# A change to a kernel

A Trainium2 kernel in Tile. Each change is traced through the code before it is run; then its result is given, and at the end why.

## The inputs

From the reference program:

~~~python
D_MODEL = 1024
BATCH = 1
SEQ = 2048
DEPTH = 1
D_DN = 512
DN_HEADS = 4
DN_HEAD_DIM = 128
CONV_WIDTH = 4
CHUNK = 64
D_ATT = 512
ATT_HEADS = 8
ATT_HEAD_DIM = 64
DILATED_PATTERNS = ((128, 1), (512, 4), (2048, 16))
N_BUCKETS = 32
MAX_DISTANCE = 2048
D_MIX = D_DN + D_ATT
D_IN = 4 * D_DN + 2 * DN_HEADS + 4 * D_ATT
EPS = 1e-6
kernel_name = "hybrid_deltanet_dilated_attention_layer"
_drawn_inputs = setup_inputs
def setup_inputs(seed: int = 0) -> dict:
    key = jax.random.key(seed)
    ks = jax.random.split(key, 11)
    x = jax.random.normal(ks[0], (BATCH, SEQ, D_MODEL), jnp.float32)
    norm_w = 1.0 + 0.1 * jax.random.normal(ks[1], (DEPTH, D_MODEL), jnp.float32)
    w_in = jax.random.normal(ks[2], (DEPTH, D_MODEL, D_IN), jnp.float32) * (D_MODEL ** -0.5)
    conv_w = jax.random.normal(ks[3], (DEPTH, CONV_WIDTH, 3 * D_DN), jnp.float32) * (CONV_WIDTH ** -0.5)
    a_log = jnp.log(jax.random.uniform(ks[4], (DEPTH, DN_HEADS), jnp.float32, minval=1.0, maxval=16.0))
    dt = jnp.exp(jax.random.uniform(ks[5], (DEPTH, DN_HEADS), jnp.float32,
                                    minval=math.log(1e-3), maxval=math.log(1e-1)))
    dt_bias = dt + jnp.log(-jnp.expm1(-dt))
    dn_norm_w = 1.0 + 0.1 * jax.random.normal(ks[6], (DEPTH, DN_HEAD_DIM), jnp.float32)
    q_norm_w = 1.0 + 0.1 * jax.random.normal(ks[7], (DEPTH, ATT_HEAD_DIM), jnp.float32)
    k_norm_w = 1.0 + 0.1 * jax.random.normal(ks[8], (DEPTH, ATT_HEAD_DIM), jnp.float32)
    rel_bias = 0.5 * jax.random.normal(ks[9], (ATT_HEADS, N_BUCKETS), jnp.float32)
    w_out = jax.random.normal(ks[10], (DEPTH, D_MIX, D_MODEL), jnp.float32) * (D_MIX ** -0.5)
    return {"x": x, "norm_w": norm_w, "w_in": w_in, "conv_w": conv_w, "a_log": a_log,
            "dt_bias": dt_bias, "dn_norm_w": dn_norm_w, "q_norm_w": q_norm_w,
            "k_norm_w": k_norm_w, "rel_bias": rel_bias, "w_out": w_out}
def setup_inputs(seed=0):
    import zlib
    import numpy as np
    out = dict(_drawn_inputs(seed))
    spreads = {}
    factors = {'q_norm_w': 8.0, 'k_norm_w': 8.0}
    for name, (base, spread) in spreads.items():
        noise = np.random.default_rng([zlib.crc32(name.encode()), seed]).standard_normal(out[name].shape)
        drawn = base * np.exp(spread * noise) if base else spread * noise
        out[name] = __import__('jax').numpy.asarray(drawn.astype(out[name].dtype))
    for name, factor in factors.items():
        out[name] = (out[name] * factor).astype(out[name].dtype)
    return out
~~~

## The kernel

This version passes the check below. Parts that the changes do not touch are left out, as marked.

~~~python
import math
from contextlib import ExitStack
import numpy as np
import concourse.bass as bass
import concourse.tile as tile
from concourse import mybir
F32 = mybir.dt.float32
F32R = mybir.dt.float32r
AF = mybir.ActivationFunctionType
ALU = mybir.AluOpType
AX = mybir.AxisListType
PSUM = bass.MemoryType.PSUM
DRAM = bass.MemoryType.DRAM
P = 128
S = 2048
D = 1024
KT = 8
NT = 16
EPS = 1e-6
NEG = -1.0e30
CH = 64
PR1A = (400000, 420000)
PE1A = 300000
PRINV = (440000, 760000)
PGATE = 1900000
PRPREP = 1200000
PROUT = 1000000
PJB = 2
SC1 = 3
QB, POB, FBB, PRB = 2, 2, 2, 3
CPE = ((0, 0, 0), (1, 1, 1))
EVE = (1, 1, 1)
PATT0 = 2400000
PSPLIT = 1950000
PATTERNS = ((128, 1), (512, 4), (2048, 16))
N_BUCKETS = 32
MAX_DISTANCE = 2048
# ... lines 38 to 48 left out
    id64 = (q == j)
    return np.concatenate([np.asarray(a, np.float32) for a in (ident, mneg, id64, tri, strict, even, odd)], 1)
def t5_bucket(dist):
    max_exact = N_BUCKETS // 2
    d = np.maximum(dist, 1).astype(np.float64)
    large = max_exact + (np.log(d / max_exact) / math.log(MAX_DISTANCE / max_exact)
                         * (N_BUCKETS - max_exact)).astype(np.int32)
    large = np.minimum(large, N_BUCKETS - 1)
    return np.where(dist < max_exact, dist, large).astype(np.int32)
def make_onehot():
    oh = np.zeros((N_BUCKETS + 1, 3, 256), np.float32)
    step = 191 - np.arange(256)
    ok = (step >= 0) & (step <= 128)
    for p, (_, r) in enumerate(PATTERNS):
        b = t5_bucket(np.clip(step, 0, 128) * r)
        oh[b[ok], p, np.nonzero(ok)[0]] = 1.0
        oh[N_BUCKETS, p, ~ok] = NEG
    return oh.reshape(N_BUCKETS + 1, 768)
def dap(t, off, dims):
    return bass.AP(tensor=t.tensor, offset=t.offset + off, ap=[list(d) for d in dims])
def hybrid(tc, xT, x, norm_w, w_in, conv_w, a_log, dt_bias, dn_norm_w, q_norm_w, k_norm_w,
# ... lines 70 to 72 left out
    def pool(name, bufs=1, side="left", space=None):
        g = tc.tile_pool(name=name, bufs=bufs, side=side, space=space) if space is not None else \
            tc.tile_pool(name=name, bufs=bufs, side=side)
        p = g.__enter__()
        opened.append(g)
        return p, g
    def close(g):
        opened.remove(g)
        g.__exit__(None, None, None)
    dma = nc.sync.dma_start
    dr, _ = pool("dr", space=DRAM)
    qkvT_d = [[dr.tile([P, 32, 2, CH], F32, name=f"cv{w}{p}") for p in range(2)] for w in range(3)]
    zs_d = dr.tile([S, 512], F32, name="zs_d")
    gate_d = [dr.tile([P, S], F32, name=f"gate{p}") for p in range(4)]
    rows_d = dr.tile([4, 4, S], F32, name="rows_d")
    rstd_d = dr.tile([1, S], F32, name="rstd_d")
    A_d = [dr.tile([2, 16, P, CH], F32, name=f"A{i}") for i in range(2)]
    Es_d = [dr.tile([2, 16, P, CH], F32, name=f"Es{i}") for i in range(2)]
    D0_d = [dr.tile([64, 32, 32], F32, name=f"D0{i}") for i in range(2)]
    qkT_d = [[dr.tile([P, S], F32, name=f"qk{w}{p}") for p in range(4)] for w in range(2)]
    v_d = dr.tile([S, 512], F32, name="v_d")
    y_d = dr.tile([S, 512], F32, name="y_d")
    bs_d = dr.tile([8, 3, 64 * 256], F32, name="bs_d")
    ml_d = [[dr.tile([2, 96, CH], F32, name=f"ml{h}{p}") for p in range(4)] for h in range(2)]
    F_d = [[dr.tile([3, 2, 1024], F32, name=f"F{h}{p}") for p in range(4)] for h in range(2)]
    mx_d = dr.tile([4, P, S], F32, name="mx_d")
    acc_d = dr.tile([S, D], F32, name="acc_d")
    cst, _ = pool("cst")
    cs = cst.tile([P, P + 2 * CH], F32, name="cs")
    ident, mneg, id64 = cs[:, :P], cs[:, P:P + CH], cs[:, P + CH:P + 2 * CH]
    nw = cst.tile([P, KT], F32, name="nw")
    cw = cst.tile([P, 12, 4], F32, name="cw")
    rstd = cst.tile([P, NT], F32, name="rstd")
    mhalf = cst.tile([P, 4], F32, name="mhalf")
    nc.vector.memset(mhalf, -0.5)
    phalf = cst.tile([P, 4], F32, name="phalf")
    nc.vector.memset(phalf, 0.5)
    ba = cst.tile([P, 8, NT], F32, name="ba")
    egl = [cst.tile([P, 64], F32, name=f"egl{i}") for i in range(2)]
    gc_u = cst.tile([P, 64], F32, name="gc_u")
    negc_u = cst.tile([P, 64], F32, name="negc_u")
    etl_u = cst.tile([P, 64], F32, name="etl_u")
    beta_u = cst.tile([P, 64], F32, name="beta_u")
    qw = cst.tile([P, 2], F32, name="qw")
    rs2 = cst.tile([P, NT], F32, name="rs2")
    ssqk = cst.tile([P, 64], F32, name="ssqk")
    sA_u = cst.tile([P, 64], F32, name="sA_u")
    ssqq = cst.tile([P, 64], F32, name="ssqq")
    ssqo = cst.tile([P, 64], F32, name="ssqo")
    xp0, xp0_g = pool("xp0", side="right")
    xp1, xp1_g = pool("xp1", side="left")
    xh, xl = {}, {}
    def alloc_x(tb, p_):
        xh[tb] = p_.tile([P, KT, 512], F32R, name=f"xh{tb % 2}")
        xl[tb] = p_.tile([P, KT, 512], F32R, name=f"xl{tb % 2}")
    for tb in range(4):
        alloc_x(tb, xp0 if tb < 2 else xp1)
    wp, wp_g = pool("wp", side="right")
    psA, psA_g = pool("psA", side="right", space=PSUM)
    def load_w(c0, n, eng, alt=None):
        ws = []
        for hf in range(2):
            raw = wp.tile([P, 4, 260], F32, name="wraw", bufs=2)
            dma(raw[:, :, :n], dap(w_in, hf * 512 * 4104 + c0, [[4104, P], [128 * 4104, 4], [1, n]]))
            if alt is not None and hf:
                wh = alt.tile([P, 4, 260], F32R, name="whz")
                wl = alt.tile([P, 4, 260], F32R, name="wlz")
            else:
                wh = wp.tile([P, 4, 260], F32R, name="wh", bufs=3)
                wl = wp.tile([P, 4, 260], F32R, name="wl", bufs=3)
            nc.scalar.activation(wh[:, :, :n], raw[:, :, :n], AF.Copy)
            eng.tensor_tensor(wl[:, :, :n], raw[:, :, :n], wh[:, :, :n].bitcast(F32), op=ALU.subtract)
            ws += [(wh, wl, k) for k in range(4)]
        return ws
    def proj_tok(ps, ws, tt, n):
        tb, o = divmod(tt, 4)
        for kt in range(KT):
            wh, wl, k = ws[kt]
            sh = xh[tb][:, kt, o * P:(o + 1) * P]
            sl = xl[tb][:, kt, o * P:(o + 1) * P]
            nc.tensor.matmul(ps[:, :n], sh, wh[:, k, :n], start=kt == 0, stop=False)
            nc.tensor.matmul(ps[:, :n], sh, wl[:, k, :n], start=False, stop=False)
            nc.tensor.matmul(ps[:, :n], sl, wh[:, k, :n], start=False, stop=kt == KT - 1)
    def proj_ch(ps, ws, c, tb):
        for kt in range(KT):
            wh, wl, k = ws[kt]
            nc.tensor.matmul(ps, wh[:, k, c * P:(c + 1) * P], xh[tb][:, kt, :], start=kt == 0, stop=False)
            nc.tensor.matmul(ps, wh[:, k, c * P:(c + 1) * P], xl[tb][:, kt, :], start=False, stop=False)
            nc.tensor.matmul(ps, wl[:, k, c * P:(c + 1) * P], xh[tb][:, kt, :], start=False, stop=kt == KT - 1)
    sp0, sp0_g = pool("sp0")
    dma(nw, norm_w)
    dnw_b = sp0.tile([P, P], F32, name="dnw_b")
    wz = [load_w(1536, 260, nc.vector), load_w(1796, 260, nc.vector, sp0)]
    nw_b = nw[:, :, None].to_broadcast([P, KT, P])
    def split_x(tt, p_, bufs):
        tb, o = divmod(tt, 4)
        xr = p_.tile([P, 1024], F32, name="big", bufs=bufs).rearrange("p (k c) -> p k c", k=KT)
        dma(xr, dap(xT, tt * P, [[S, P], [128 * S, KT], [1, P]]))
        nc.vector.tensor_tensor(xr, xr, nw_b, op=ALU.mult)
        hs = xh[tb][:, :, o * P:(o + 1) * P]
        nc.scalar.activation(hs, xr, AF.Copy)
        nc.vector.tensor_tensor(xl[tb][:, :, o * P:(o + 1) * P], xr, hs.bitcast(F32), op=ALU.subtract)
    for tt in range(NT):
        split_x(tt, sp0, 2)
        xn = sp0.tile([P, D], F32, name="xn", bufs=2)
        dma(xn, x[tt * P:(tt + 1) * P, :])
        ssq = sp0.tile([P, 1], F32, name="ssq", bufs=2)
        nc.scalar.activation(xn, xn, AF.Square, accum_out=ssq)
        nc.vector.tensor_scalar(ssq, ssq, 1.0 / D, EPS, op0=ALU.mult, op1=ALU.add)
        nc.gpsimd.tensor_tensor(rstd[:, tt:tt + 1], ssq, mhalf[:, :1], op=ALU.pow)
        zt = sp0.tile([P, 512], F32, name="zt", bufs=2)
        for b in range(2):
            ps = psA.tile([P, 512], F32, name="pj", bufs=PJB)
            proj_tok(ps, wz[b], tt, 260)
            n = 260 if b == 0 else 252
            if tt == 0 and b == 0:
                dma(dnw_b, dap(dn_norm_w, 0, [[0, P], [1, P]]))
                dma(cw, conv_w)
                dma(cs, consts[:, :P + 2 * CH])
                for w, src in enumerate((q_norm_w, k_norm_w)):
                    for s_ in range(2):
                        dma(qw[s_ * CH:(s_ + 1) * CH, w:w + 1], dap(src, 0, [[1, CH], [1, 1]]))
                nc.vector.tensor_scalar(qw[:, 0:1], qw[:, 0:1], 0.125, None, op0=ALU.mult)
            nc.scalar.activation(zt[:, b * 260:b * 260 + n], ps[:, :n], AF.Silu, scale=rstd[:, tt:tt + 1])
            if b:
                nc.vector.tensor_scalar(ba[:, :, tt], ps[:, 252:260], rstd[:, tt:tt + 1], None, op0=ALU.mult)
        nc.gpsimd.tensor_tensor(zt.rearrange("p (h d) -> p h d", h=4), zt.rearrange("p (h d) -> p h d", h=4),
                                dnw_b[:, None, :].to_broadcast([P, 4, P]), op=ALU.mult)
        dma(zs_d[tt * P:(tt + 1) * P, :], zt)
    rb = sp0.tile([N_BUCKETS + 1, 8], F32, name="rb")
    nc.vector.memset(rb, 1.0)
    dma(rb[:N_BUCKETS, :], rel_bias)
    oh = sp0.tile([N_BUCKETS + 1, 768], F32, name="oh")
    dma(oh, onehot)
    bv = sp0.tile([8, 3, 256], F32, name="bv")
    for i in range(2):
        pb = psA.tile([P, 512], F32, name="pm", bufs=1)
        n = 512 - 256 * i
        nc.tensor.matmul(pb[:8, :n], rb, oh[:, i * 512:i * 512 + n], start=True, stop=True)
        nc.vector.tensor_copy(bv.rearrange("p a b -> p (a b)")[:, i * 512:i * 512 + n], pb[:8, :n])
    for i in range(3):
        dma(dap(bs_d, i * 64 * 256, [[3 * 64 * 256, 8], [256, 64], [1, 256]]),
            bv[:, i, None, :].to_broadcast([8, 64, 256]))
    pr = psA.tile([P, 512], F32, name="pm", bufs=1)
    nc.tensor.transpose(pr[:NT, :P], rstd, ident)
    rr = sp0.tile([NT, P], F32, name="rr")
    nc.vector.tensor_copy(rr, pr[:NT, :P])
    dma(dap(rstd_d, 0, [[P, NT], [1, P]]), rr)
    close(sp0_g)
    spc, spc_g = pool("spc")
    rstd_b = spc.tile([P, S], F32, name="rstd_b")
    dma(rstd_b, dap(rstd_d, 0, [[0, P], [1, S]]))
    sp1, sp1_g = pool("sp1")
    msk = sp1.tile([P, 4, P], F32, name="msk")
    dma(msk.rearrange("p a b -> p (a b)"), consts[:, P + 2 * CH:])
    def small(name):
        return sp1.tile([P, 64], F32, name=name)
    bt = ba[:, 0:4, :].rearrange("p h t -> p (h t)")
    at = ba[:, 4:8, :]
    be = small("be")
    nc.scalar.activation(be, bt, AF.Exp, scale=-1.0)
    nc.vector.tensor_scalar(be, be, 1.0, None, op0=ALU.add)
    nc.vector.reciprocal(be, be)
    dtb = sp1.tile([P, 4], F32, name="dtb")
    dma(dtb, dap(dt_bias, 0, [[0, P], [1, 4]]))
    ea = sp1.tile([P, 4], F32, name="ea")
    dma(ea, dap(a_log, 0, [[0, P], [1, 4]]))
    nc.scalar.activation(ea, ea, AF.Exp)
    t_, mt, e_, d_, w_, w2, pl, g_ = (small(n) for n in ("t_", "mt", "e_", "d_", "w_", "w2", "pl", "g_"))
# ... lines 242 to 247 left out
    nc.vector.tensor_tensor(w_, e_, d_, op=ALU.mult)
    nc.vector.tensor_tensor(w2, w_, w_, op=ALU.mult)
# ... lines 250 to 252 left out
    nc.vector.scalar_tensor_tensor(pl, pl, 1.0, w_, op0=ALU.add, op1=ALU.mult)
# ... lines 254 to 257 left out
    pg = psA.tile([P, 512], F32, name="pm", bufs=1)
    for k in range(4):
        nc.tensor.matmul(pg[:, k * 64:(k + 1) * 64], msk[:, k], g_, start=True, stop=True)
    gct = sp1.tile([P, 2, 64], F32, name="gct")
# ... lines 262 to 264 left out
    pt_ = psA.tile([P, 512], F32, name="pm", bufs=1)
    for k, src in enumerate((gct[:, 0], gct[:, 1], be)):
        nc.tensor.transpose(pt_[:64, k * P:(k + 1) * P], src, ident)
    rw = sp1.tile([64, 4, P], F32, name="rw")
# ... lines 269 to 271 left out
    ul = sp1.tile([64, 3, P], F32, name="ul")
    for pair in range(2):
# ... lines 274 to 276 left out
    pu = psA.tile([P, 512], F32, name="pm", bufs=1)
# ... lines 278 to 287 left out
    def conv_proj(w, pair):
        ws = load_w(w * 512 + pair * 256, 256, nc.gpsimd)
        for c in range(2):
            ct = w * 4 + pair * 2 + c
            prev = None
            for tb in range(4):
                ps = psA.tile([P, 512], F32, name="pj", bufs=PJB)
                proj_ch(ps, ws, c, tb)
                u = spc.tile([P, 3 + 512], F32, name="cu", bufs=2)
# ... lines 297 to 302 left out
                y = spc.tile([P, 512], F32, name="cy", bufs=3)
# ... lines 304 to 309 left out
    def gate_proj(tbs, p_, rs):
        for g2 in range(2):
            ws = load_w(3592 + g2 * 256, 256, nc.gpsimd)
            for c in range(2):
                for i, tb in enumerate(tbs):
                    ps = psA.tile([P, 512], F32, name="pj", bufs=PJB)
                    proj_ch(ps, ws, c, tb)
                    y = p_.tile([P, 512], F32, name="cy", bufs=3)
                    nc.vector.tensor_tensor(y, ps, rs[:, i * 512:(i + 1) * 512], op=ALU.mult)
                    nc.scalar.activation(y, y, AF.Silu)
                    dma(gate_d[g2 * 2 + c][:, tb * 512:(tb + 1) * 512], y)
    for pair in range(2):
        conv_proj(1, pair)
    psD, psD_g = pool("psD", space=PSUM)
    def stage1a(pair, c0):
        hf, cc = divmod(c0, 16)
        u0 = pair * 32 + c0
        kT = mid.tile([P, 4, 2, CH], F32, name="kT1", bufs=1)
        dma(kT, qkvT_d[1][pair][:, c0:c0 + 4])
        gcr = mid.tile([P, 4 * CH], F32, name="t0", bufs=2)
        for s_ in range(2):
            dma(gcr[s_ * CH:(s_ + 1) * CH, :],
                dap(rows_d, (2 * pair + s_) * S + c0 * CH, [[0, CH], [1, 256]]))
        kk = psD.tile([P, 4, CH], F32, name="A", bufs=2)
# ... lines 334 to 339 left out
        a4 = mid.tile([P, 4 * CH], F32, name="t1", bufs=2).rearrange("p (u i) -> p u i", u=4)
        E = mid.tile([P, 4 * CH], F32, name="t2", bufs=3).rearrange("p (u i) -> p u i", u=4)
# ... lines 342 to 352 left out
        nc.vector.tensor_tensor(a4, kk, E, op=ALU.mult)
# ... lines 354 to 356 left out
    def inverse(hf):
        L = mid.tile([P, 1024], F32, name="big", bufs=3).rearrange("p (a b) -> p a b", a=32)
        Tt = mid.tile([P, 1024], F32, name="big", bufs=3).rearrange("p (a b) -> p a b", a=32)
        pr_ = mid.tile([P, 1024], F32, name="big", bufs=3).rearrange("p (a b) -> p a b", a=32)
# ... lines 361 to 369 left out
        D0 = pr_
# ... lines 371 to 374 left out
    for hf in range(2):
# ... lines 376 to 383 left out
        for pair in range(2):
            conv_proj(w, pair)
    gate_proj((2, 3), spc, rstd_b[:, 1024:])
    close(spc_g)
    close(xp1_g)
    dn, dn_g = pool("dn")
    sg, sg_g = pool("sg", side="right")
    rs0 = sg.tile([P, 1024], F32, name="rs0")
    dma(rs0, dap(rstd_d, 0, [[0, P], [1, 1024]]))
    tc.cur_priority = PGATE
    gate_proj((0, 1), sg, rs0)
    close(sg_g)
    def stage2(pair, c0):
        hf, cc = divmod(c0, 16)
        u0 = pair * 32 + c0
        m0 = pair * 32 + cc * 2
        g = {}
        kT = dn.tile([P, 4, 2, CH], F32, name="kT", bufs=3)
        qT = dn.tile([P, 4, 2, CH], F32, name="qT", bufs=2)
        vT = dn.tile([P, 4, 2, CH], F32, name="vT", bufs=1)
        dma(kT, qkvT_d[1][pair][:, c0:c0 + 4])
        dma(qT, qkvT_d[0][pair][:, c0:c0 + 4])
        dma(vT, qkvT_d[2][pair][:, c0:c0 + 4])
        Qd = dn.tile([P, 4, 2, CH], F32, name="Qd", bufs=3)
        for s_ in range(2):
            dma(Qd[:, :, s_], dap(rows_d, (12 + 2 * pair + s_) * S + c0 * CH, [[0, P], [CH, 4], [1, CH]]))
        nc.gpsimd.tensor_tensor(Qd, Qd, qT, op=ALU.mult)
        E = dn.tile([P, 4, CH], F32, name="E2", bufs=2)
        dma(E, Es_d[hf][pair, cc:cc + 4].rearrange("u p i -> p u i"))
        TT = dn.tile([P, 4, CH], F32, name="TT", bufs=3)
        D0 = dn.tile([P, 4, 32], F32, name="D0t", bufs=2)
        Xs = dn.tile([P, 4, 32], F32, name="Xs", bufs=1)
        dma(TT, A_d[hf][pair, cc:cc + 4].rearrange("u p i -> p u i"))
        for s_ in range(2):
            a = s_ * CH
            dma(D0[a:a + 32], dap(D0_d[hf], (m0 + s_) * 1024, [[32, 32], [2048, 4], [1, 32]]))
        px = psD.tile([P, 2, 4, 32], F32, name="A", bufs=2)
        for u in range(4):
            for s_ in range(2):
                a, b = s_ * CH, s_ * CH + 32
                nc.tensor.matmul(px[b:b + 32, 0, u], TT[a:a + 32, u, 32:64], D0[a:a + 32, u], start=True, stop=True)
        for s_ in range(2):
            b = s_ * CH + 32
            nc.vector.tensor_copy(Xs[b:b + 32], px[b:b + 32, 0])
        for u in range(4):
            for s_ in range(2):
                a, b = s_ * CH, s_ * CH + 32
                nc.tensor.matmul(px[a:a + 32, 1, u], Xs[b:b + 32, u], TT[b:b + 32, u, 32:64], start=True, stop=True)
        for s_ in range(2):
            a = s_ * CH
            nc.scalar.mul(TT[a:a + 32, :, 32:64], px[a:a + 32, 1], -1.0)
        pq = psD.tile([P, 2, 4, CH], F32, name="A", bufs=2)
        for u in range(4):
            for s_ in range(2):
                a = s_ * CH
                kc, qc = kT[:, u, s_], qT[:, u, s_]
                nc.tensor.matmul(pq[a:a + CH, 0, u], kc, qc, start=True, stop=True)
                nc.tensor.matmul(pq[a:a + CH, 1, u], qc, qc, start=True, stop=True)
        at_ = dn.tile([P, 4, CH], F32, name="at_", bufs=3)
        nc.vector.tensor_tensor(at_, pq[:, 0], E, op=ALU.mult)
        for u in range(4):
            nc.vector.tensor_tensor_reduce(out=E[:, u], in0=pq[:, 1, u], in1=id64, scale=1.0, scalar=0.0,
                                           op0=ALU.mult, op1=ALU.add, accum_out=ssqq[:, u0 + u:u0 + u + 1])
        sk = dn.tile([P, 2, 4], F32, name="sk", bufs=2)
        nc.vector.tensor_tensor(sk[:, 0], sA_u[:, u0:u0 + 4], etl_u[:, u0:u0 + 4], op=ALU.mult)
        nc.vector.tensor_scalar(sk[:, 1], ssqk[:, u0:u0 + 4], EPS, None, op0=ALU.add)
        nc.gpsimd.tensor_tensor(sk[:, 1], sk[:, 1], phalf[:, :4], op=ALU.pow)
        Ks = dn.tile([P, 4, P], F32, name="Ks", bufs=3)
        kV = dn.tile([P, 4, P], F32, name="kV", bufs=3)
        for w, (src, dst) in enumerate(((kT, Ks), (vT, kV))):
            tp = psD.tile([P, 4, P], F32, name="A", bufs=2)
            for u in range(4):
                nc.tensor.transpose(tp[:, u], src[:, u].rearrange("p s i -> p (s i)"), ident)
            if w == 0:
                nc.vector.tensor_tensor(dst, tp, sk[:, 0, :, None].to_broadcast([P, 4, P]), op=ALU.mult)
            else:
                for u in range(4):
                    nc.scalar.mul(dst[:, u], tp[:, u], sk[:, 1, u:u + 1])
        o4 = dn.tile([P, 4, P], F32, name="o4", bufs=2)
        return dict(kT=kT, Qd=Qd, TT=TT, at=at_, Ks=Ks, kV=kV, o4=o4)
    VNb = []
    for i in range(2):
        VNb.append([dn.tile([P, 2, P], F32, name=f"VN{i}{j}") for j in range(2)])
        for t in VNb[i]:
            nc.gpsimd.memset(t, 0.0)
    Sst = []
    for pair in range(2):
        s0 = dn.tile([P, 2, P], F32, name=f"S{pair}", bufs=2)
        nc.vector.memset(s0, 0.0)
        Sst.append(s0)
    def chain(pair, c, g):
        u = c % 4
        col = pair * 32 + c
        S0 = Sst[pair]
        pcs = psD.tile([P, 4, P], F32, name="C", bufs=2)
        pc, su = pcs[:, 0:2], pcs[:, 2:4]
        po = psD.tile([P, P], F32, name="O", bufs=1)
        for s_ in range(2):
            nc.tensor.matmul(pc[s_ * CH:(s_ + 1) * CH, 0], g["kT"][:, u, s_], S0[:, s_], start=True, stop=True)
        R = dn.tile([P, P], F32, name="R", bufs=2)
        nc.vector.scalar_tensor_tensor(R, pc[:, 0], negc_u[:, col:col + 1], g["kV"][:, u], op0=ALU.mult, op1=ALU.add)
        for s_ in range(2):
            a = slice(s_ * CH, (s_ + 1) * CH)
            nc.tensor.matmul(pc[a, 1], g["TT"][a, u], R[a], start=True, stop=True)
        VN = VNb[pair][c % 2]
        nc.vector.tensor_copy(VN[:CH, 0], pc[:CH, 1])
        nc.scalar.copy(VN[CH:, 1], pc[CH:, 1])
        nc.tensor.matmul(su, g["Ks"][:, u], VN, start=True, stop=True)
        S1 = dn.tile([P, 2, P], F32, name=f"S{pair}", bufs=2)
        for s_ in range(2):
            h = 2 * pair + s_
            nc.vector.scalar_tensor_tensor(S1[:, s_], S0[:, s_], egl[c % 2][:, h * NT + c // 2:h * NT + c // 2 + 1],
                                           su[:, s_], op0=ALU.mult, op1=ALU.add)
        Sst[pair] = S1
        for s_ in range(2):
            a = slice(s_ * CH, (s_ + 1) * CH)
            nc.tensor.matmul(po[a], g["Qd"][:, u, s_], S0[:, s_], start=True, stop=False)
            nc.tensor.matmul(po[a], g["at"][a, u], VN[a, s_], start=False, stop=True)
        jk = dn.tile([P, P], F32, name="jk", bufs=1)
        nc.scalar.copy(g["o4"][:, u], po)
        nc.scalar.activation(jk, po, AF.Square, accum_out=ssqo[:, col:col + 1])
    def dn_out(pair, c0, g):
        u0 = pair * 32 + c0
        zs = dn.tile([P, 4, P], F32, name="zs", bufs=1)
        for s_ in range(2):
            h = 2 * pair + s_
            dma(zs[s_ * CH:(s_ + 1) * CH], dap(zs_d, c0 * CH * 512 + h * P, [[512, CH], [CH * 512, 4], [1, P]]))
        f = dn.tile([P, 2, 4], F32, name="f", bufs=2)
        nc.vector.tensor_scalar(f[:, 0], ssqq[:, u0:u0 + 4], EPS, EPS * P, op0=ALU.add, op1=ALU.mult)
        nc.vector.scalar_tensor_tensor(f[:, 1], ssqo[:, u0:u0 + 4], 1.0 / P, f[:, 0], op0=ALU.mult, op1=ALU.add)
        nc.gpsimd.tensor_tensor(f[:, 1], f[:, 1], mhalf[:, :4], op=ALU.pow)
# ... lines 515 to 517 left out
        for s_ in range(2):
# ... lines 519 to 521 left out
    prio = {"chain": 1000000, "prep": PRPREP, "out": PROUT}
    def at_prio(k, f, *args):
        tc.cur_priority = prio[k]
        r = f(*args)
        prio[k] = tc.cur_priority
        return r
    G = {}
    for p_ in range(2):
        G[p_] = at_prio("prep", stage2, p_, 0)
    for c0 in range(0, 32, 4):
        cur = dict(G)
        for u in range(4):
            for p_ in range(2):
                at_prio("chain", chain, p_, c0 + u, cur[p_])
            if u == 0:
                for p_ in range(2):
                    if c0 + 4 < 32:
                        G[p_] = at_prio("prep", stage2, p_, c0 + 4)
        for p_ in range(2):
            at_prio("out", dn_out, p_, c0, cur[p_])
    close(psD_g)
    close(dn_g)
    late = []
    def att_post(w, g2, tt, ps):
        qn = mid.tile([P, 4 * CH], F32, name="t2", bufs=3)
        nc.scalar.copy(qn, ps)
        qn = qn.rearrange("p (h d) -> p h d", h=4)
        sq = mid.tile([P, 4 * CH], F32, name="t0", bufs=2).rearrange("p (h d) -> p h d", h=4)
        nc.gpsimd.tensor_tensor(sq, qn, qn, op=ALU.mult)
        ss = mid.tile([P, 4], F32, name="ss", bufs=4)
# ... lines 552 to 556 left out
        def rest():
            pt = psA.tile([P, 2, P], F32, name="pm", bufs=1)
            for j in range(2):
                nc.tensor.transpose(pt[:, j, :], qn[:, 2 * j:2 * j + 2, :].rearrange("p h d -> p (h d)"), ident)
            qs = mid.tile([P, 2, P], F32, name="qs", bufs=2)
            nc.scalar.mul(qs, pt, qw[:, w:w + 1])
            for j in range(2):
                dma(qkT_d[w][2 * g2 + j][:, tt * P:(tt + 1) * P], qs[:, j, :])
        late.append(rest)
    def att_proj(hf):
        for g2 in range(2):
            for w in (1, 0, 2):
                ws = load_w(2056 + w * 512 + g2 * 256, 256, nc.gpsimd)
                for tt in range(hf * 8, hf * 8 + 8):
                    ps = psA.tile([P, 512], F32, name="pj", bufs=PJB)
                    proj_tok(ps, ws, tt, 256)
                    ps = ps[:, :256]
                    if w == 2:
                        vs = mid.tile([P, 4 * CH], F32, name="t1", bufs=2)
# ... lines 576 to 587 left out
    for tb in (2, 3):
# ... lines 589 to 595 left out
    def att_half(at, kbuf, psT, psX, hf, p):
# ... lines 597 to 599 left out
        q1 = at.tile([P, 1024], F32, name="q1", bufs=QB)
# ... lines 601 to 603 left out
        bias = at.tile([P, 3, 192], F32, name="bias", bufs=2)
        for s_ in range(2):
# ... lines 606 to 608 left out
        ml = at.tile([P, 3, 2, 16], F32, name="ml", bufs=2)
        ops = []
        def psum(name, ring, nbuf):
            i = turn[name] = turn.get(name, -1) + 1
            ps = ring[i % len(ring)] if hf else psT
            return ps.tile([P, 384], F32, name=name, bufs=nbuf if ps is psT else 1)
        def block(pat, unit, subs, tr, cps, plan, V, pv, c0):
# ... lines 616 to 625 left out
            pr = at.tile([P, 384], F32, name="pr", bufs=PRB)
# ... lines 627 to 647 left out
        L, H, A_ = slice(0, 64), slice(64, P), slice(0, P)
        for pat, r in enumerate(R3):
            q, k = (t_.rearrange("p (i c) -> p c i", c=r) for t_ in (q1, k1))
            op = at.tile([P, 1024], F32, name=f"op{pat}", bufs=2)
            ops.append(op)
            V = None
            for tg in range(8):
                pv = PV
                if pat < 2:
# ... lines 657 to 661 left out
                    if r == 1 and tl % 4 == 0:
                        v0 = max(t - 1, 0)
                        n = t + 4 - v0
                        V = at.tile([P, 8, P], F32, name="V", bufs=2)
                        dma(V[:, :n], dap(v_d, v0 * P * 512 + p * P, [[512, P], [P * 512, n], [1, P]]))
                        vo = -v0
                    elif r == 4 and tl == 0:
                        V = at.tile([P, 8, P], F32, name="V", bufs=2)
# ... lines 670 to 684 left out
                else:
                    c = 2 * tg
                    if tg % 4 == 0:
                        V = at.tile([P, 8, P], F32, name="V", bufs=2)
# ... lines 689 to 712 left out
        mr = at.tile([96, P], F32, name="mr")
# ... lines 714 to 716 left out
        mm = at.tile([32, 3, 2, CH], F32, name="mm")
# ... lines 718 to 722 left out
        def nat(i, pat):
            return mm[:, pat, i].rearrange("p (c j) -> p j c", c=R3[pat])
        def shp(ap, pat):
            return ap.rearrange("p (j c) -> p j c", c=R3[pat])
        M = at.tile([32, CH], F32, name="M")
        e = at.tile([32, 3, CH], F32, name="e")
        lt = at.tile([32, CH], F32, name="lt")
        lp = at.tile([32, CH], F32, name="lp")
# ... lines 731 to 743 left out
        for qd in range(2):
            Fb = at.tile([P, 3, 512], F32, name="Fb", bufs=FBB)
            for s_ in range(2):
                dma(Fb[s_ * CH:(s_ + 1) * CH], dap(Fd, s_ * 1024 + qd * 512, [[0, CH], [2 * 1024, 3], [1, 512]]))
            gt = at.tile([P, 512], F32, name="gt", bufs=2)
# ... lines 749 to 758 left out
    at, at_g = pool("at")
    psT, psT_g = pool("psT", space=PSUM)
    K0 = at.tile([P, S], F32, name="K0")
    PV = psT.tile([P, 512], F32, name="pv", bufs=1)
    PT = [at.tile([P, 4, P], F32, name=f"pT{i}") for i in range(3)]
# ... lines 764 to 773 left out
    psX, psX_g = pool("psX", side="right", space=PSUM)
    tc.cur_priority = 3500000
    wo, wo_g = pool("wo", side="right")
    K1 = wo.tile([P, S], F32, name="K1")
    W = []
    for kt in range(KT):
        raw = wo.tile([P, D], F32, name="res", bufs=2)
        dma(raw, w_out[kt * P:(kt + 1) * P, :])
        wh = wo.tile([P, D], F32R, name=f"woh{kt}")
        wl = wo.tile([P, D], F32R, name=f"wol{kt}")
        nc.scalar.activation(wh, raw, AF.Copy)
        nc.vector.tensor_tensor(wl, raw, wh.bitcast(F32), op=ALU.subtract)
        W.append((wh, wl))
    def out_split(src, n, name="mh", bufs=3):
        mh = wo.tile([P, n, P], F32R, name=name, bufs=bufs)
        mlo = wo.tile([P, n, P], F32R, name=name + "l", bufs=bufs)
        nc.scalar.copy(mh, src)
        nc.vector.tensor_tensor(mlo, src, mh.bitcast(F32), op=ALU.subtract)
        return mh, mlo
    def out_mm(ps, bufs, tt, ops, res_src, dst):
        sl = slice(tt * P, (tt + 1) * P)
        res = wo.tile([P, D], F32, name="res", bufs=2)
        dma(res, res_src[sl, :])
        for b in range(2):
            cs_ = slice(b * 512, (b + 1) * 512)
            po = ps.tile([P, 512], F32, name="po", bufs=bufs)
            for i, (h, l, (wh, wl)) in enumerate(ops):
                nc.tensor.matmul(po, h, wh[:, cs_], start=i == 0, stop=False)
                nc.tensor.matmul(po, h, wl[:, cs_], start=False, stop=False)
                nc.tensor.matmul(po, l, wh[:, cs_], start=False, stop=i == len(ops) - 1)
            nc.vector.tensor_tensor(res[:, cs_], po, res[:, cs_], op=ALU.add)
        dma(dst[sl, :], res)
    def dn_ops(ps, name, bufs, tt):
        yt = wo.tile([P, 512], F32, name="yt", bufs=3)
        dma(yt, y_d[tt * P:(tt + 1) * P, :])
        yT = ps.tile([P, 512], F32, name=name, bufs=bufs).rearrange("p (k c) -> p k c", k=4)
        for k in range(4):
            nc.tensor.transpose(yT[:, k], yt[:, k * P:(k + 1) * P], ident)
        h, l = out_split(yT, 4)
        return [(h[:, k], l[:, k], W[k]) for k in range(4)]
    def att_ops(tt, n):
        mt = wo.tile([P, 512], F32, name="yt", bufs=3).rearrange("p (k c) -> p k c", k=4)
        dma(mt[:, :n], mx_d[:n, :, tt * P:(tt + 1) * P].rearrange("k p c -> p k c"))
        h, l = out_split(mt[:, :n], 4) if n == 4 else out_split(mt[:, :n], n, "mq", 3)
        return [(h[:, i], l[:, i], W[4 + i]) for i in range(n)]
    def last_ops(t0):
        mt = wo.tile([P, 512], F32, name="yt", bufs=3).rearrange("p (k c) -> p k c", k=4)
        dma(mt.rearrange("p a b -> p (a b)"), mx_d[3, :, t0 * P:(t0 + 4) * P])
        h, l = out_split(mt, 4, "mw", 2)
        return [[(h[:, i], l[:, i], W[7])] for i in range(4)]
    Q1, Q2 = range(8, 11), range(11, 16)
    tc.cur_priority = 4000000
    for tt in list(range(8)) + list(Q2):
        out_mm(psX, POB, tt, dn_ops(psX, "po", POB, tt), x, acc_d)
    tc.cur_priority = 5000000
    for p in range(4):
        att_half(at, [K0, K1], psT, psX, 1, p)
    tc.cur_priority = 6000000
    for tt in range(8):
        out_mm(psX, POB, tt, att_ops(tt, 4), acc_d, out)
    for tt in Q2:
        out_mm(psX, POB, tt, att_ops(tt, 3), acc_d, acc_d)
    close(psX_g)
    close(psT_g)
    psO, psO_g = pool("psO2", space=PSUM)
    q1 = [dn_ops(psO, "yT", 1, tt) + att_ops(tt, 3) for tt in Q1]
    last = last_ops(8) + last_ops(12)
    for tt, o in zip(Q1, q1):
        out_mm(psO, 7, tt, o + last[tt - 8], x, out)
    for tt in Q2:
        out_mm(psO, 7, tt, last[tt - 8], acc_d, out)
    for g in reversed(list(opened)):
        close(g)
def kernel(x, norm_w, w_in, conv_w, a_log, dt_bias, dn_norm_w, q_norm_w, k_norm_w, rel_bias, w_out):
    import concourse.bacc as _bacc
    from concourse.bass_utils import run_bass_kernel_spmd as _run
    f = np.ascontiguousarray
    arrays = dict(
        xT=f(np.asarray(x)[0].T), x=f(np.asarray(x)[0]),
        norm_w=f(np.asarray(norm_w)[0].reshape(KT, P).T), w_in=f(np.asarray(w_in)[0]),
        conv_w=f(np.asarray(conv_w)[0].reshape(4, 12, P).transpose(2, 1, 0)),
        a_log=f(a_log), dt_bias=f(dt_bias), dn_norm_w=f(dn_norm_w), q_norm_w=f(q_norm_w), k_norm_w=f(k_norm_w),
        rel_bias=f(np.asarray(rel_bias).T), w_out=f(np.asarray(w_out)[0]),
        consts=make_consts(), onehot=make_onehot())
    nc = _bacc.Bacc("TRN2", target_bir_lowering=False, num_devices=1)
    args = {k: nc.dram_tensor("in_" + k, a.shape, mybir.dt.from_np(a.dtype), kind="ExternalInput").ap()
            for k, a in arrays.items()}
    out = nc.dram_tensor("out_0_dram", (S, D), F32, kind="ExternalOutput").ap()
    with tile.TileContext(nc, schedule_with_timeline_sim=True) as tc:
        hybrid(tc, **args, out=out)
    r = _run(nc, [{"in_" + k: a for k, a in arrays.items()}], core_ids=[0])
    return np.asarray(r.results[0]["out_0_dram"]).reshape(1, S, D)
~~~

## The check

Each version is built for the chip and then run in the instruction-level simulator with its race detector on. The run must end, and the outputs must be finite and agree with the reference within bounds. A version can fail by a data race, a semaphore race, a deadlock, NaN or inf, wrong values, a read of memory that it has not written, or a refusal by the build. The simulator fills memory that was never written with NaN and refuses most reads of bytes that still belong to an earlier tile. Tile gives a tile its slot at its first write; tiles of one tag take their slots in the order in which the code first writes them, while other ready work may be reordered; a deadlock over slots is found when the kernel is built. The race detector takes semaphore waits and drains, with what follows from them, as order. Queue order serves between TensorE's matmuls and transposes, except in the row-tile case below; on another engine it does not order a compute instruction's write after an earlier compute instruction's read, whatever the distance. It also counts as data races, when nothing orders them, two engines on one PSUM bank and 32-partition quadrant, reads included; two matmuls from different row tiles of one tiling mode into one bank and quadrant; and two Pool instructions in which different Q7 cores both read or both write the same 16 partitions, the cores being counted from each operand's start partition. A wait on an engine's compute instruction covers its earlier compute instructions. Most reads of SBUF or PSUM bytes last written under another tensor's name are refused, padding included.

## Change 1, to the kernel above

~~~diff
--- before.py
+++ after.py
@@ -25,13 +25,15 @@
 PGATE = 1900000
 PRPREP = 1200000
 PROUT = 1000000
+VNE = 0
+SUM = 0
 PJB = 2
 SC1 = 3
 QB, POB, FBB, PRB = 2, 2, 2, 3
 CPE = ((0, 0, 0), (1, 1, 1))
 EVE = (1, 1, 1)
 PATT0 = 2400000
-PSPLIT = 1950000
+PSPLIT = 2500000
 PATTERNS = ((128, 1), (512, 4), (2048, 16))
 N_BUCKETS = 32
 MAX_DISTANCE = 2048
@@ -132,7 +134,7 @@
     def load_w(c0, n, eng, alt=None):
         ws = []
         for hf in range(2):
-            raw = wp.tile([P, 4, 260], F32, name="wraw", bufs=2)
+            raw = (wp if alt is None else alt).tile([P, 4, 260], F32, name="wraw", bufs=2)
             dma(raw[:, :, :n], dap(w_in, hf * 512 * 4104 + c0, [[4104, P], [128 * 4104, 4], [1, n]]))
             if alt is not None and hf:
                 wh = alt.tile([P, 4, 260], F32R, name="whz")
@@ -144,15 +146,14 @@
             eng.tensor_tensor(wl[:, :, :n], raw[:, :, :n], wh[:, :, :n].bitcast(F32), op=ALU.subtract)
             ws += [(wh, wl, k) for k in range(4)]
         return ws
-    def proj_tok(ps, ws, tt, n):
+    def proj_tok(ps, ws, tt, n, by_part=False):
         tb, o = divmod(tt, 4)
-        for kt in range(KT):
-            wh, wl, k = ws[kt]
-            sh = xh[tb][:, kt, o * P:(o + 1) * P]
-            sl = xl[tb][:, kt, o * P:(o + 1) * P]
-            nc.tensor.matmul(ps[:, :n], sh, wh[:, k, :n], start=kt == 0, stop=False)
-            nc.tensor.matmul(ps[:, :n], sh, wl[:, k, :n], start=False, stop=False)
-            nc.tensor.matmul(ps[:, :n], sl, wh[:, k, :n], start=False, stop=kt == KT - 1)
+        jobs = [(kt, x_, w_) for kt in range(KT) for x_, w_ in ((xh, 0), (xh, 1), (xl, 0))]
+        if by_part:
+            jobs = [jobs[3 * kt + i] for i in (0, 2, 1) for kt in range(KT)]
+        for j, (kt, x_, w_) in enumerate(jobs):
+            w = ws[kt][w_][:, ws[kt][2], :n]
+            nc.tensor.matmul(ps[:, :n], x_[tb][:, kt, o * P:(o + 1) * P], w, start=j == 0, stop=j == len(jobs) - 1)
     def proj_ch(ps, ws, c, tb):
         for kt in range(KT):
             wh, wl, k = ws[kt]
@@ -162,18 +163,24 @@
     sp0, sp0_g = pool("sp0")
     dma(nw, norm_w)
     dnw_b = sp0.tile([P, P], F32, name="dnw_b")
-    wz = [load_w(1536, 260, nc.vector), load_w(1796, 260, nc.vector, sp0)]
-    nw_b = nw[:, :, None].to_broadcast([P, KT, P])
-    def split_x(tt, p_, bufs):
+    def split_x(tt, p_, bufs, parts=1):
         tb, o = divmod(tt, 4)
         xr = p_.tile([P, 1024], F32, name="big", bufs=bufs).rearrange("p (k c) -> p k c", k=KT)
-        dma(xr, dap(xT, tt * P, [[S, P], [128 * S, KT], [1, P]]))
-        nc.vector.tensor_tensor(xr, xr, nw_b, op=ALU.mult)
-        hs = xh[tb][:, :, o * P:(o + 1) * P]
-        nc.scalar.activation(hs, xr, AF.Copy)
-        nc.vector.tensor_tensor(xl[tb][:, :, o * P:(o + 1) * P], xr, hs.bitcast(F32), op=ALU.subtract)
+        hs, ls = (t[tb][:, :, o * P:(o + 1) * P] for t in (xh, xl))
+        n = KT // parts
+        for i in range(parts):
+            k = slice(i * n, (i + 1) * n)
+            dma(xr[:, k], dap(xT, tt * P + i * n * 128 * S, [[S, P], [128 * S, n], [1, P]]))
+        for i in range(parts):
+            k = slice(i * n, (i + 1) * n)
+            nc.vector.tensor_tensor(xr[:, k], xr[:, k], nw[:, k, None].to_broadcast([P, n, P]), op=ALU.mult)
+            nc.scalar.activation(hs[:, k], xr[:, k], AF.Copy)
+            nc.vector.tensor_tensor(ls[:, k], xr[:, k], hs[:, k].bitcast(F32), op=ALU.subtract)
+    split_x(0, sp0, 2, 2)
+    wz = [load_w(1536, 260, nc.vector), load_w(1796, 260, nc.gpsimd, sp0)]
     for tt in range(NT):
-        split_x(tt, sp0, 2)
+        if tt:
+            split_x(tt, sp0, 2)
         xn = sp0.tile([P, D], F32, name="xn", bufs=2)
         dma(xn, x[tt * P:(tt + 1) * P, :])
         ssq = sp0.tile([P, 1], F32, name="ssq", bufs=2)
@@ -183,10 +190,11 @@
         zt = sp0.tile([P, 512], F32, name="zt", bufs=2)
         for b in range(2):
             ps = psA.tile([P, 512], F32, name="pj", bufs=PJB)
-            proj_tok(ps, wz[b], tt, 260)
+            proj_tok(ps, wz[b], tt, 260, tt == 0)
             n = 260 if b == 0 else 252
             if tt == 0 and b == 0:
                 dma(dnw_b, dap(dn_norm_w, 0, [[0, P], [1, P]]))
+            if tt == 3 and b == 0:
                 dma(cw, conv_w)
                 dma(cs, consts[:, :P + 2 * CH])
                 for w, src in enumerate((q_norm_w, k_norm_w)):
@@ -199,20 +207,6 @@
         nc.gpsimd.tensor_tensor(zt.rearrange("p (h d) -> p h d", h=4), zt.rearrange("p (h d) -> p h d", h=4),
                                 dnw_b[:, None, :].to_broadcast([P, 4, P]), op=ALU.mult)
         dma(zs_d[tt * P:(tt + 1) * P, :], zt)
-    rb = sp0.tile([N_BUCKETS + 1, 8], F32, name="rb")
-    nc.vector.memset(rb, 1.0)
-    dma(rb[:N_BUCKETS, :], rel_bias)
-    oh = sp0.tile([N_BUCKETS + 1, 768], F32, name="oh")
-    dma(oh, onehot)
-    bv = sp0.tile([8, 3, 256], F32, name="bv")
-    for i in range(2):
-        pb = psA.tile([P, 512], F32, name="pm", bufs=1)
-        n = 512 - 256 * i
-        nc.tensor.matmul(pb[:8, :n], rb, oh[:, i * 512:i * 512 + n], start=True, stop=True)
-        nc.vector.tensor_copy(bv.rearrange("p a b -> p (a b)")[:, i * 512:i * 512 + n], pb[:8, :n])
-    for i in range(3):
-        dma(dap(bs_d, i * 64 * 256, [[3 * 64 * 256, 8], [256, 64], [1, 256]]),
-            bv[:, i, None, :].to_broadcast([8, 64, 256]))
     pr = psA.tile([P, 512], F32, name="pm", bufs=1)
     nc.tensor.transpose(pr[:NT, :P], rstd, ident)
     rr = sp0.tile([NT, P], F32, name="rr")
@@ -392,12 +386,26 @@
     dma(rs0, dap(rstd_d, 0, [[0, P], [1, 1024]]))
     tc.cur_priority = PGATE
     gate_proj((0, 1), sg, rs0)
+    rb = sg.tile([N_BUCKETS + 1, 8], F32, name="rb")
+    nc.vector.memset(rb, 1.0)
+    dma(rb[:N_BUCKETS, :], rel_bias)
+    oh = sg.tile([N_BUCKETS + 1, 768], F32, name="oh")
+    dma(oh, onehot)
+    bv = sg.tile([8, 3, 256], F32, name="bv")
+    for i in range(2):
+        pb = psA.tile([P, 512], F32, name="pm", bufs=1)
+        n = 512 - 256 * i
+        nc.tensor.matmul(pb[:8, :n], rb, oh[:, i * 512:i * 512 + n], start=True, stop=True)
+        nc.vector.tensor_copy(bv.rearrange("p a b -> p (a b)")[:, i * 512:i * 512 + n], pb[:8, :n])
+    for i in range(3):
+        dma(dap(bs_d, i * 64 * 256, [[3 * 64 * 256, 8], [256, 64], [1, 256]]),
+            bv[:, i, None, :].to_broadcast([8, 64, 256]))
     close(sg_g)
     def stage2(pair, c0):
         hf, cc = divmod(c0, 16)
         u0 = pair * 32 + c0
         m0 = pair * 32 + cc * 2
-        g = {}
+        g0 = c0 // 2 + pair
         kT = dn.tile([P, 4, 2, CH], F32, name="kT", bufs=3)
         qT = dn.tile([P, 4, 2, CH], F32, name="qT", bufs=2)
         vT = dn.tile([P, 4, 2, CH], F32, name="vT", bufs=1)
@@ -408,42 +416,46 @@
         for s_ in range(2):
             dma(Qd[:, :, s_], dap(rows_d, (12 + 2 * pair + s_) * S + c0 * CH, [[0, P], [CH, 4], [1, CH]]))
         nc.gpsimd.tensor_tensor(Qd, Qd, qT, op=ALU.mult)
+        q2 = dn.tile([P, 4, 2, CH], F32, name="q2", bufs=1)
+        nc.gpsimd.tensor_tensor(q2, qT, qT, op=ALU.mult)
         E = dn.tile([P, 4, CH], F32, name="E2", bufs=2)
         dma(E, Es_d[hf][pair, cc:cc + 4].rearrange("u p i -> p u i"))
-        TT = dn.tile([P, 4, CH], F32, name="TT", bufs=3)
+        TT = TTb[g0 % 3]
         D0 = dn.tile([P, 4, 32], F32, name="D0t", bufs=2)
         Xs = dn.tile([P, 4, 32], F32, name="Xs", bufs=1)
-        dma(TT, A_d[hf][pair, cc:cc + 4].rearrange("u p i -> p u i"))
         for s_ in range(2):
             a = s_ * CH
+            dma(TT[a:a + CH, :, a:a + CH], A_d[hf][pair, cc:cc + 4, a:a + CH].rearrange("u p i -> p u i"))
             dma(D0[a:a + 32], dap(D0_d[hf], (m0 + s_) * 1024, [[32, 32], [2048, 4], [1, 32]]))
         px = psD.tile([P, 2, 4, 32], F32, name="A", bufs=2)
         for u in range(4):
             for s_ in range(2):
                 a, b = s_ * CH, s_ * CH + 32
-                nc.tensor.matmul(px[b:b + 32, 0, u], TT[a:a + 32, u, 32:64], D0[a:a + 32, u], start=True, stop=True)
+                nc.tensor.matmul(px[b:b + 32, 0, u], TT[a:a + 32, u, b:b + 32], D0[a:a + 32, u], start=True, stop=True)
         for s_ in range(2):
             b = s_ * CH + 32
             nc.vector.tensor_copy(Xs[b:b + 32], px[b:b + 32, 0])
         for u in range(4):
             for s_ in range(2):
                 a, b = s_ * CH, s_ * CH + 32
-                nc.tensor.matmul(px[a:a + 32, 1, u], Xs[b:b + 32, u], TT[b:b + 32, u, 32:64], start=True, stop=True)
-        for s_ in range(2):
-            a = s_ * CH
-            nc.scalar.mul(TT[a:a + 32, :, 32:64], px[a:a + 32, 1], -1.0)
+                nc.tensor.matmul(px[a:a + 32, 1, u], Xs[b:b + 32, u], TT[b:b + 32, u, b:b + 32], start=True, stop=True)
+        for s_ in range(2):
+            a, b = s_ * CH, s_ * CH + 32
+            nc.scalar.mul(TT[a:a + 32, :, b:b + 32], px[a:a + 32, 1], -1.0)
         pq = psD.tile([P, 2, 4, CH], F32, name="A", bufs=2)
         for u in range(4):
             for s_ in range(2):
                 a = s_ * CH
-                kc, qc = kT[:, u, s_], qT[:, u, s_]
-                nc.tensor.matmul(pq[a:a + CH, 0, u], kc, qc, start=True, stop=True)
-                nc.tensor.matmul(pq[a:a + CH, 1, u], qc, qc, start=True, stop=True)
-        at_ = dn.tile([P, 4, CH], F32, name="at_", bufs=3)
-        nc.vector.tensor_tensor(at_, pq[:, 0], E, op=ALU.mult)
+                nc.tensor.matmul(pq[a:a + CH, 0, u], kT[:, u, s_], qT[:, u, s_], start=True, stop=True)
         for u in range(4):
-            nc.vector.tensor_tensor_reduce(out=E[:, u], in0=pq[:, 1, u], in1=id64, scale=1.0, scalar=0.0,
-                                           op0=ALU.mult, op1=ALU.add, accum_out=ssqq[:, u0 + u:u0 + u + 1])
+            for s_ in range(2):
+                a = s_ * CH
+                nc.tensor.matmul(pq[a:a + CH, 1, 0, u:u + 1], q2[:, u, s_], ones1, start=True, stop=True)
+        at_ = ATb[g0 % 3]
+        for s_ in range(2):
+            a = slice(s_ * CH, (s_ + 1) * CH)
+            nc.vector.tensor_tensor(at_[a, :, a], pq[a, 0], E[a], op=ALU.mult)
+        nc.vector.tensor_copy(ssqq[:, u0:u0 + 4], pq[:, 1, 0, 0:4])
         sk = dn.tile([P, 2, 4], F32, name="sk", bufs=2)
         nc.vector.tensor_tensor(sk[:, 0], sA_u[:, u0:u0 + 4], etl_u[:, u0:u0 + 4], op=ALU.mult)
         nc.vector.tensor_scalar(sk[:, 1], ssqk[:, u0:u0 + 4], EPS, None, op0=ALU.add)
@@ -461,11 +473,14 @@
                     nc.scalar.mul(dst[:, u], tp[:, u], sk[:, 1, u:u + 1])
         o4 = dn.tile([P, 4, P], F32, name="o4", bufs=2)
         return dict(kT=kT, Qd=Qd, TT=TT, at=at_, Ks=Ks, kV=kV, o4=o4)
-    VNb = []
-    for i in range(2):
-        VNb.append([dn.tile([P, 2, P], F32, name=f"VN{i}{j}") for j in range(2)])
-        for t in VNb[i]:
+    ones1 = dn.tile([P, 1], F32, name="ones1")
+    nc.gpsimd.memset(ones1, 1.0)
+    TTb, ATb = [], []
+    for i in range(3):
+        for lst, nm in ((TTb, "TT"), (ATb, "at")):
+            t = dn.tile([P, 4, P], F32, name=f"{nm}{i}")
             nc.gpsimd.memset(t, 0.0)
+            lst.append(t)
     Sst = []
     for pair in range(2):
         s0 = dn.tile([P, 2, P], F32, name=f"S{pair}", bufs=2)
@@ -476,29 +491,34 @@
         col = pair * 32 + c
         S0 = Sst[pair]
         pcs = psD.tile([P, 4, P], F32, name="C", bufs=2)
-        pc, su = pcs[:, 0:2], pcs[:, 2:4]
-        po = psD.tile([P, P], F32, name="O", bufs=1)
+        pos = psD.tile([P, 2, P], F32, name="O", bufs=1)
+        if SUM:
+            pc, su, po = pcs[:, 0:2], (pcs[:, 2], pos[:, 0]), pcs[:, 3]
+        else:
+            pc, su, po = pcs[:, 0:2], (pcs[:, 2], pos[:, 1]), pos[:, 0]
         for s_ in range(2):
             nc.tensor.matmul(pc[s_ * CH:(s_ + 1) * CH, 0], g["kT"][:, u, s_], S0[:, s_], start=True, stop=True)
         R = dn.tile([P, P], F32, name="R", bufs=2)
         nc.vector.scalar_tensor_tensor(R, pc[:, 0], negc_u[:, col:col + 1], g["kV"][:, u], op0=ALU.mult, op1=ALU.add)
+        nc.tensor.matmul(pc[:, 1], g["TT"][:, u], R, start=True, stop=True)
+        VN = dn.tile([P, P], F32, name=f"VN{pair}", bufs=2)
+        if VNE:
+            nc.scalar.copy(VN, pc[:, 1])
+        else:
+            nc.vector.tensor_copy(VN, pc[:, 1])
         for s_ in range(2):
             a = slice(s_ * CH, (s_ + 1) * CH)
-            nc.tensor.matmul(pc[a, 1], g["TT"][a, u], R[a], start=True, stop=True)
-        VN = VNb[pair][c % 2]
-        nc.vector.tensor_copy(VN[:CH, 0], pc[:CH, 1])
-        nc.scalar.copy(VN[CH:, 1], pc[CH:, 1])
-        nc.tensor.matmul(su, g["Ks"][:, u], VN, start=True, stop=True)
+            nc.tensor.matmul(su[s_], g["Ks"][a, u], VN[a], start=True, stop=True)
         S1 = dn.tile([P, 2, P], F32, name=f"S{pair}", bufs=2)
         for s_ in range(2):
             h = 2 * pair + s_
             nc.vector.scalar_tensor_tensor(S1[:, s_], S0[:, s_], egl[c % 2][:, h * NT + c // 2:h * NT + c // 2 + 1],
-                                           su[:, s_], op0=ALU.mult, op1=ALU.add)
+                                           su[s_], op0=ALU.mult, op1=ALU.add)
         Sst[pair] = S1
         for s_ in range(2):
             a = slice(s_ * CH, (s_ + 1) * CH)
             nc.tensor.matmul(po[a], g["Qd"][:, u, s_], S0[:, s_], start=True, stop=False)
-            nc.tensor.matmul(po[a], g["at"][a, u], VN[a, s_], start=False, stop=True)
+        nc.tensor.matmul(po, g["at"][:, u], VN, start=False, stop=True)
         jk = dn.tile([P, P], F32, name="jk", bufs=1)
         nc.scalar.copy(g["o4"][:, u], po)
         nc.scalar.activation(jk, po, AF.Square, accum_out=ssqo[:, col:col + 1])
@@ -790,9 +810,9 @@
         nc.scalar.copy(mh, src)
         nc.vector.tensor_tensor(mlo, src, mh.bitcast(F32), op=ALU.subtract)
         return mh, mlo
-    def out_mm(ps, bufs, tt, ops, res_src, dst):
+    def out_mm(ps, bufs, tt, ops, res_src, dst, rp, rb):
         sl = slice(tt * P, (tt + 1) * P)
-        res = wo.tile([P, D], F32, name="res", bufs=2)
+        res = rp.tile([P, D], F32, name="res", bufs=rb)
         dma(res, res_src[sl, :])
         for b in range(2):
             cs_ = slice(b * 512, (b + 1) * 512)
@@ -802,7 +822,10 @@
                 nc.tensor.matmul(po, h, wl[:, cs_], start=False, stop=False)
                 nc.tensor.matmul(po, l, wh[:, cs_], start=False, stop=i == len(ops) - 1)
             nc.vector.tensor_tensor(res[:, cs_], po, res[:, cs_], op=ALU.add)
-        dma(dst[sl, :], res)
+            if rp is not wo:
+                dma(dst[sl, cs_], res[:, cs_])
+        if rp is wo:
+            dma(dst[sl, :], res)
     def dn_ops(ps, name, bufs, tt):
         yt = wo.tile([P, 512], F32, name="yt", bufs=3)
         dma(yt, y_d[tt * P:(tt + 1) * P, :])
@@ -824,24 +847,25 @@
     Q1, Q2 = range(8, 11), range(11, 16)
     tc.cur_priority = 4000000
     for tt in list(range(8)) + list(Q2):
-        out_mm(psX, POB, tt, dn_ops(psX, "po", POB, tt), x, acc_d)
+        out_mm(psX, POB, tt, dn_ops(psX, "po", POB, tt), x, acc_d, wo, 2)
     tc.cur_priority = 5000000
     for p in range(4):
         att_half(at, [K0, K1], psT, psX, 1, p)
     tc.cur_priority = 6000000
     for tt in range(8):
-        out_mm(psX, POB, tt, att_ops(tt, 4), acc_d, out)
+        out_mm(psX, POB, tt, att_ops(tt, 4), acc_d, out, wo, 2)
     for tt in Q2:
-        out_mm(psX, POB, tt, att_ops(tt, 3), acc_d, acc_d)
-    close(psX_g)
+        out_mm(psX, POB, tt, att_ops(tt, 3), acc_d, acc_d, wo, 2)
     close(psT_g)
     psO, psO_g = pool("psO2", space=PSUM)
+    close(at_g)
+    tl, tl_g = pool("tl")
     q1 = [dn_ops(psO, "yT", 1, tt) + att_ops(tt, 3) for tt in Q1]
     last = last_ops(8) + last_ops(12)
     for tt, o in zip(Q1, q1):
-        out_mm(psO, 7, tt, o + last[tt - 8], x, out)
+        out_mm(psO, 4, tt, o + last[tt - 8], x, out, tl, 8)
     for tt in Q2:
-        out_mm(psO, 7, tt, last[tt - 8], acc_d, out)
+        out_mm((psO, psX)[tt % 2], (4, POB)[tt % 2], tt, last[tt - 8], acc_d, out, tl, 8)
     for g in reversed(list(opened)):
         close(g)
 def kernel(x, norm_w, w_in, conv_w, a_log, dt_bias, dn_norm_w, q_norm_w, k_norm_w, rel_bias, w_out):
~~~

### Trace

1. The hunks in order.
 - Constants: `VNE = 0`, `SUM = 0`, `PSPLIT` becomes 2500000.
 - `load_w`: `wraw` comes from `alt` (sp0) for the second z weight.
 - `proj_tok`: the matmul order is taken from `jobs`, with `by_part` for tt 0.
 - `split_x`: optional parts; tt 0 is split before the weights, and the second weight is split on gpsimd.
 - The loads of cw, cs and qw move to tt 3.
 - The rb/oh/bv block moves to pool `sg`.
 - `stage2`: TT and at become persistent buffers `TTb[g0 % 3]` and `ATb[g0 % 3]` of [P,4,P]; `q2` and `ones1` are new.
 - `chain`: `pos` is [P,2,P]; TT, at and VN are used over all 128 partitions; su is split over two banks.
 - Tail: `out_mm` gains `rp, rb`; psX stays open, `at` closes, pool `tl` opens, psO holds 4 po tiles.

2. `proj_tok`. For kt 0..7 there are 24 jobs. Job index 3*kt+i with i in (0, 2, 1) visits each once, and start and stop fall on j = 0 and 23. The sum is the same, so this closes.

3. `split_x` with parts=2: n = 4, and the offsets are `i * 4 * 128 * S` with k slices 0:4 and 4:8. All of xr, hs and ls are written, and `nw` is loaded just above. Pool takes SBUF operands only in `load_w(..., nc.gpsimd, sp0)`. Closes.

4. Moved constants. Does anything read cw, cs or qw before tt 3? `ident` is first used in the rstd transpose after the tt loop, and the qw scale stays inside the moved block. The bias block in `sg` writes bs_d before the attention. The memset of rb precedes the DMA over its first 32 rows, and row 32 keeps 1.0. Closes.

5. `chain` PSUM. `pos` is 1 KiB per partition, one bank. su[0] goes to the pcs bank from rows 0..63, su[1] to the pos bank from rows 64..127, so the two row tiles do not share a bank. su[1] has start=True and clears the written bits of the pos bank. It is written before the po group in the code, and su[1] and po lie in one tile, so queue order keeps it in front. The Trainium skill's PSUM page says that a `first_mm` clears the bits over the whole bank in the quadrants written. The po group then opens with two starts, on quadrants 0..1 and 2..3, and closes with one full-height matmul without start. The values are consistent.

6. Zeros outside the diagonal blocks. `nc.gpsimd.memset(t, 0.0)` covers all of TT and at, while stage2 writes only `[a:a+CH, :, a:a+CH]` and `at_[a, :, a]`. The upper-right 32 columns at `b:b + 32` lie inside each block. `VN` is written over all 128 rows, R too. No unwritten byte is read.

7. The sum of squares. `q2` is [P,4,2,CH]; the matmul with `ones1` gives 64 rows × 1 column in `pq[a:a+CH, 1, 0, u:u+1]`, and columns 0..3 are read. Closes.

8. Rotation of TTb and ATb. `g0 = c0 // 2 + pair`. Calls in code order: (0,0) gives 0, (1,0) gives 1, (0,4) gives 2, (1,4) gives 3. Modulo 3 the buffers are 0, 1, 2, 0. Is buffer 0 free in code order when stage2(1,4) writes it?
 The driver for c0 = 0 runs chain(0,0), chain(1,0), then, under `if u == 0`, stage2(0,4) and stage2(1,4), and only then chain(0,1), chain(1,1), chain(0,2) and so on. So chain(0,1..3) still holds `cur[0]["TT"]` = TTb[0] and `cur[0]["at"]` = ATb[0], and these are traced after stage2(1,4) has written them.
 In the old code each call made a new tile of tag TT or at_. The fourth merely waited for a slot, and chain(0,1) read its own tile. Now these are single named tiles, so dependencies follow the code order: chain(0,1) reads after the writes of stage2(1,4). `tc.cur_priority` orders ready work and does not alter that dependency.

9. Does that only give the wrong chunk's data, or does it also stop? Follow what the write of ATb[0] by stage2(1,4) needs. `at_[a, :, a]` needs `pq`, hence the new kT. `kT` has bufs=3, and (0,0), (1,0), (0,4) hold all three slots. The fourth kT needs the release of kT(0,0), whose readers include chain(0,3): `g["kT"][:, u, s_]` with u = 3.
 - chain(0,3) needs the state written by chain(0,2), through `su[s_]`.
 - su[1] of chain(0,2) is in `pos`, tag O, bufs=1. Its slot comes only after the `pos` tiles of chain(0,1) and chain(1,1) are released.
 - `pos` of chain(0,1) is released after `nc.scalar.copy(g["o4"][:, u], po)`, which follows `nc.tensor.matmul(po, g["at"][:, u], VN, start=False, stop=True)` with at = ATb[0].
 - That matmul, by step 8, waits for the write of ATb[0] by stage2(1,4).
 The circle is closed: at(1,4) → kT(1,4) → release of kT(0,0) → chain(0,3) → chain(0,2) → pos → chain(0,1) → at(1,4).

10. Can any schedule break it? Slots of one tag are taken in code order, so pos of chain(0,2) cannot pass that of chain(0,1), and kT(1,4) cannot take another slot sooner: kT(1,0) is held by chain(1,3), behind the same pos queue, and kT(0,4) by later chains. None of the edges is a priority choice. The left-out parts of stage2 and dn_out hold no line that would give kT a fourth slot, since the printed line says `bufs=3`.

11. The tail. `res` in `tl` has 8 buffers, and psO uses 4 + 1 banks beside psX, whose other tags lie partly in left-out lines of `block`. That total cannot be formed. Growth in `dn` is about 6 KiB: six 2 KiB buffers for six of 1 KiB, q2 at 2 KiB, and VN 2 KiB smaller. Its total cannot be formed from the printed lines either.

12. Weighing. The wrong contents of TTb[0] and ATb[0] would give wrong values if the run went on, but the slot cycle of step 9 is present on every schedule, already in the first round of c0, and is met while the kernel is built. A space refusal is possible but not shown by any line. The forecast is a deadlock over slots.

Verdict before the run: it deadlocks (chance of passing: 3 in 100).

### Result

The version deadlocked.

~~~text
DeadlockException: Deadlock detected!
Tile zs_4828 (needed by I-4829, InstDMACopy from kernel.py::530) is waiting for a slot of tag 'zs' (without tag= or offset=, a tile's tag is its name) of pool 'dn' (bufs=1); all of that tag's slots are held by zs_4815.
Tile kT_4612 (needed by I-4615, InstDMACopy from kernel.py::412) is waiting for a slot of tag 'kT' (without tag= or offset=, a tile's tag is its name) of pool 'dn' (bufs=3); all of that tag's slots are held by kT_4323, kT_4406, kT_4529.
Tile Qd_4618 (needed by I-4619, InstDMACopy from kernel.py::417) is waiting for a slot of tag 'Qd' (without tag= or offset=, a tile's tag is its name) of pool 'dn' (bufs=3); all of that tag's slots are held by Qd_4329, Qd_4412, Qd_4535.
Tile qT_4965 (needed by I-4968, InstDMACopy from kernel.py::413) is waiting for a slot of tag 'qT' (without tag= or offset=, a tile's tag is its name) of pool 'dn' (bufs=2); all of that tag's slots are held by qT_4613, qT_4882.
Tile E2_4976 (needed by I-4977, InstDMACopy from kernel.py::422) is waiting for a slot of tag 'E2' (without tag= or offset=, a tile's tag is its name) of pool 'dn' (bufs=2); all of that tag's slots are held by E2_4624, E2_4893.
Tile f_5170 (needed by I-5171, InstTensorScalarPtr from kernel.py::532) is waiting for a slot of tag 'f' (without tag= or offset=, a tile's tag is its name) of pool 'dn' (bufs=2); all of that tag's slots are held by f_4818, f_4831.
Tile q2_4891 (needed by I-4892, InstTensorTensor from kernel.py::420) is waiting for a slot of tag 'q2' (without tag= or offset=, a tile's tag is its name) of pool 'dn' (bufs=1); all of that tag's slots are held by q2_4622.
Tile vT_4883 (needed by I-4886, InstDMACopy from kernel.py::414) is waiting for a slot of tag 'vT' (without tag= or offset=, a tile's tag is its name) of pool 'dn' (bufs=1); all of that tag's slots are held by vT_4614.
[cut]
~~~

## Trying a fix

Steps 8 and 9 found it: kT_4612, the fourth kT, waits for kT_4323, kT_4406 and kT_4529, while chain(0,1) waits for that stage2(1,4)'s write of TTb[0] and ATb[0]. That stage2 call must follow chain(0,3) in the code. The message is cut.

~~~diff
--- before.py
+++ after.py
@@ -554,8 +554,7 @@
             for p_ in range(2):
                 at_prio("chain", chain, p_, c0 + u, cur[p_])
-            if u == 0:
-                for p_ in range(2):
-                    if c0 + 4 < 32:
-                        G[p_] = at_prio("prep", stage2, p_, c0 + 4)
+            if u in (0, 3) and c0 + 4 < 32:
+                p_ = u // 3
+                G[p_] = at_prio("prep", stage2, p_, c0 + 4)
         for p_ in range(2):
             at_prio("out", dn_out, p_, c0, cur[p_])
~~~

Pair 0 is prepared after u = 0, pair 1 after u = 3. Each reused TTb or ATb entry then has all its earlier readers before the new write, and three kT slots suffice in code order, so the circle is gone. No bytes are added. The risk lies in what the deadlock hid: left-out lines and the raised PSPLIT. Chance of passing: 80 in 100.

The patched version passed the check.

The run confirms that the slot circle is gone; the patched version was not run on a chip. The patch cures the fault. "must follow chain(0,3)" holds only for three buffers of each: by the code, four buffers of each with `% 4` would leave every reader before the new write in the old call order too, at 4 KiB more in `dn`; that version was not run. The risks the forecast drew from left-out lines did not show; the space and tail hunks were not tested alone.

## Why change 1 failed

Tile orders conflicting accesses to one named tile, such as a write and a read of the same bytes, as the code traces them, and a priority does not change that. This comes from the code and Tile's dependency tracking. Before the change, TT and at_ came from slot tags with bufs=3: a call made ahead wrote its own tile and waited only for a slot, so readers of the earlier tile traced later were unaffected.

On a chip. The build stops while the instructions are being ordered, so no program exists and nothing reaches a chip.

The trace in hindsight. Steps 8 and 9 decided it, and they hold. The recount agrees: `g0` 0, 1, 2, 3, three kT slots, and about 6 KiB growth in `dn`. Step 10 leaned on "left-out parts of stage2 and dn_out", although stage2 is printed in full; the conclusion needs only `bufs=3`. The wrong contents of buffer 0 named in step 12 come from the same early write, and the patched version does not have them. Its pass also settles for the check the open space totals of step 11, and the bank-sharing of su[1] and po in step 5.

To carry over. When slot-allocated tiles are replaced by named buffers rotated by index, list for each call which buffer it takes and check that every reader of the earlier use is traced before the new write. Here one call traced before the last readers of the buffer it reuses was enough to close a slot cycle; the other call of that round, also made ahead, took a buffer that was free and did no harm.
